# A change to a kernel

A Trainium2 kernel in raw Bass. Each change is traced through the code before it is run; then its result is given, and at the end why.

## The inputs

From the reference program:

~~~python
D_MODEL = 1024
BATCH = 1
SEQ = 512
DEPTH = 1
MIX_WIDTH = D_MODEL
CONV_WIDTH = MIX_WIDTH // 2
CONV_GROUPS = 8
CONV_K = 3
MLSTM_HEADS = 4
MLSTM_V_DIM = (MIX_WIDTH - CONV_WIDTH) // MLSTM_HEADS
MLSTM_QK_DIM = MLSTM_V_DIM // 2
CHUNK = 128
D_FF = 2816
FFN_RESIDUAL_SCALE = 0.5
EPS = 1e-6
NEG_INF = -1e30
IN_SIZES = (CONV_WIDTH, CONV_WIDTH, CONV_WIDTH,
            MLSTM_HEADS * MLSTM_QK_DIM, MLSTM_HEADS * MLSTM_QK_DIM,
            MLSTM_HEADS * MLSTM_V_DIM, MLSTM_HEADS * MLSTM_V_DIM,
            2 * MLSTM_HEADS, 2 * MLSTM_HEADS)
W_IN_COLS = sum(IN_SIZES)
N_HEADS = 16
HEAD_DIM = D_MODEL // N_HEADS
D_ATTN = N_HEADS * HEAD_DIM
BLOCK_Q = 128
SB_SCALE = HEAD_DIM ** -0.5
POOL_WINDOWS = (2, 4, 8, 16)
N_POOL_GROUPS = len(POOL_WINDOWS)
D_POOL = D_MODEL
POOL_GROUP_DIM = D_POOL // N_POOL_GROUPS
SPLITS = (D_ATTN, D_ATTN, D_ATTN, D_ATTN, D_POOL, D_POOL, D_MODEL, D_MODEL)
IN_COLS = sum(SPLITS)
_drawn_inputs = setup_inputs
def setup_inputs(seed=0):
    out = dict(first_inputs(seed))
    for name, value in second_inputs(seed + 1).items():
        if name != "x":
            out[name + "_2"] = value
    return out
def setup_inputs(seed=0):
    import zlib
    import numpy as np
    out = dict(_drawn_inputs(seed))
    spreads = {}
    factors = {'conv_b': 4.475,
     'gate_i_bias': 8.0,
     'mlstm_norm': 3.189,
     'norm_ffn2_post': 3.614,
     'norm_gain_2': 8.0,
     'b_ada_2': 8.0,
     'pool_scale_2': 8.0}
    for name, (base, spread) in spreads.items():
        noise = np.random.default_rng([zlib.crc32(name.encode()), seed]).standard_normal(out[name].shape)
        drawn = base * np.exp(spread * noise) if base else spread * noise
        out[name] = __import__('jax').numpy.asarray(drawn.astype(out[name].dtype))
    for name, factor in factors.items():
        out[name] = (out[name] * factor).astype(out[name].dtype)
    return out
~~~

## The kernel

This version passes the check below. Parts that the changes do not touch are left out, as marked.

~~~python
import concourse.bass as bass
from concourse import mybir
from contextlib import ExitStack
fp32 = mybir.dt.float32
f32r = mybir.dt.float32r
bf16 = mybir.dt.bfloat16
ALU = mybir.AluOpType
ACT = mybir.ActivationFunctionType
AX = mybir.AxisListType
P = 128
T = 512
TB = T // P
D = 1024
KD = D // P
FF = 2816
KF = FF // P
SLOT = 2048
CB = SLOT // KD
# ... lines 19 to 22 left out
COLS = slice(0, T // 2), slice(T // 2, T)
HEADS = 4
DK = 64
DV = 128
CONV = 512
QO, KO, VO, OO, GO = 3 * CONV, 3 * CONV + 256, 3 * CONV + 512, 3 * CONV + 1024, 3 * CONV + 1536
# ... lines 29 to 36 stand in the diff
S_MO = S_MIX + 12
S_F2I = S_MO + 4
S_F2O = S_F2I + NFI
S_ATT = S_F2O + NFO
# ... lines 41 to 66 left out
WORK = {}
for _, _, during in MIXER:
    for k in sorted(during):
        for step in during[k]:
# ... lines 71 to 76 stand in the diff
          10: [("PV", 0), ("T", 1, 0)], 12: [("T", 1, 1)], 13: [("T", 1, 2)], 15: [("T", 1, 3)]}
ATT_ACT = {0: [("v2",), ("Q", 0, 0), ("sum", 1), ("Q", 0, 1), ("hi", 0, 0), ("V",)], 1: [("Q", 0, 2)], 2: [("Q", 0, 3), ("gah",)],
           4: [("T", 0, 0), ("hi", 0, 1), ("Q", 1, 0)], 5: [("T", 0, 1)], 7: [("T", 0, 2), ("sz",), ("Q", 1, 1)],
# ... lines 80 to 86 left out
class Chain:
    def __init__(self, engine, sem):
        self.engine, self.sem, self.base, self.n, self.i, self.per = engine, sem, 0, 0, None, 0
    def enter(self, i, per, start=0):
        self.base, self.n, self.i, self.per = self.base + self.n - start * per, 0, i, per
    def leave(self, end):
        assert self.n == self.per, self.n
        self.base, self.n, self.i = self.base + end * self.per, 0, None
    def link(self, instruction):
        self.n += 1
        at = self.base + self.n
        if self.i is not None:
            at = self.i * self.per + at
        instruction.then_inc(self.sem, 1)
        self.engine.wait_ge(self.sem, at)
def program(nc, a, out):
    with ExitStack() as ctx:
        keep = ctx
        def sb(name, shape, dt=fp32, where=None):
            return (where or keep).enter_context(nc.sbuf_tensor(name, shape, dt))
        def sem(name):
            return ctx.enter_context(nc.semaphore(name))
        xT = sb("xT", [P, KD, T])
# ... lines 110 to 115 stand in the diff
        rstd = sb("rstd", [P, T])
# ... lines 117 to 119 left out
        tt = sb("tt", [P, 2, T])
# ... lines 121 to 128 left out
        par = sb("par", [P, P])
# ... lines 130 to 138 left out
        h7 = sb("h7", [P, T])
# ... lines 140 to 149 stand in the diff
            xtok = sb("xtok", [P, TB, D], where=phase)
        with ExitStack() as phase:
# ... lines 152 to 156 left out
        with ExitStack() as phase:
# ... lines 158 to 181 left out
            with ExitStack() as inner:
                k2m = sb("k2m", [P, 2, T], f32r, where=inner)
                q2m = sb("q2m", [P, 2, T], f32r, where=inner)
            yB = sb("yB", [P, 4, T], where=phase)
# ... lines 186 to 191 stand in the diff
            gah = sb("gah", [P, KD, T], f32r, where=phase)
# ... lines 193 to 218 left out
        ps = ctx.enter_context(nc.psum_tensor("ps", [P, 8, T], fp32))
        raw_full = [sem(f"raw_full{i}") for i in range(2)]
        hi_done, lo_done, hi_front = sem("hi_done"), sem("lo_done"), sem("hi_front")
        raw_first, hi_first, lo_first = sem("raw_first"), sem("hi_first"), sem("lo_first")
        slot_used = sem("slot_used")
# ... lines 224 to 227 left out
        x_ready = sem("x_ready")
        x_act = sem("x_act")
        x_odd = sem("x_odd")
        sq_done, acc_step, sum_done = sem("sq_done"), sem("acc_step"), sem("sum_done")
        var_done, rstd_done, rb_done = sem("var_done"), sem("rstd_done"), sem("rb_done")
        bank_done = sem("bank_done")
# ... lines 234 to 239 stand in the diff
        sc_done, ada_in, ada_step, ada_mm, mod_done = sem("sc_done"), sem("ada_in"), sem("ada_step"), sem("ada_mm"), sem("mod_done")
        act_self, dve_self, pool_self = sem("act_self"), sem("dve_self"), sem("pool_self")
# ... lines 242 to 270 left out
        def pcol(name, k):
            return par[:, col[name] + k:col[name] + k + 1]
# ... lines 273 to 292 left out
        R_F1, R_MO, R_F2, R_OUT = 0, NFO, NFO + 4, 2 * NFO + 4
# ... lines 294 to 299 left out
        X_DVE = 5
        FIRST, OTHER = slice(SLOT // 2, SLOT), slice(0, SLOT // 2)
        XB = {0: 0, 1: X_DVE, 2: X_DVE + 2, 3: X_DVE + 4, 4: X_DVE + 8}
        XO = {1: 0, 2: 6, 3: 12}
        ACC = {0: 0, 1: 6, 2: 10, 3: 12, 4: 16, 5: 18, 6: 24, 7: 27}
        NORM = {0: 0, 1: 1, 2: 3, 3: 4, 4: 6, 5: 7, 6: 8, 7: 9}
# ... lines 306 to 327 left out
        def gained_of(o, h, c):
            if o == 0:
                return hid[:, 8 + 4 * h + c // 2, COLS[c % 2]]
            return E[:, h, c // 2, COLS[c % 2]]
# ... lines 332 to 337 stand in the diff
        def _(sp):
            for b in range(TB):
                sp.dma_start(xtok[:, b, :], a["x"][0, b * P:(b + 1) * P, :]).then_inc(x_in[b], 16)
            load_vectors(sp, vectors[9:], par_in)
            def load(n, source):
                w = raw[n % 2][:, :].rearrange("p (k c) -> p k c", k=source.shape[1])
                sp.dma_start(w, source).then_inc(raw_full[n % 2], 16)
# ... lines 345 to 348 left out
            def ffn(base_in, w_in, base_out, w_out):
                if base_in:
                    sp.wait_ge(lo_done, base_in - 1)
                    load(base_in, w_in[:, :, 0:CB])
                else:
                    w = raw[0][:, :].rearrange("p (k c) -> p k c", k=KD)
                    sp.dma_start(w[:, KD // 2:KD, :], w_in[:, KD // 2:KD, 0:CB]).then_inc(raw_first, 16)
                    sp.dma_start(w[:, 0:KD // 2, :], w_in[:, 0:KD // 2, 0:CB]).then_inc(raw_full[0], 16)
# ... lines 357 to 369 stand in the diff
                        load(base_out + j, w_out[:, bass.ds(chunk[j], 2), :])
                sp.wait_ge(lo_done, base_out + NFO - 2)
                load(base_out + NFO - 1, w_out[:, 2 * (NFO - 1):2 * NFO, :])
            ffn(S_F1I, W1I, S_F1O, W1O)
            for j, (p, kind, _) in enumerate(MIXER):
                n = S_MIX + j
                sp.wait_ge(lo_done, n - 1)
# ... lines 377 to 414 left out
        landed = {}
# ... lines 416 to 418 left out
        def _(pool):
# ... lines 420 to 445 left out
            def add_squares(stage):
                for j in range(1, 7):
# ... lines 448 to 450 left out
                    nc.gpsimd.tensor_tensor(acc[:], sq[:, 0, :] if j == 1 else acc[:], sq[:, j % 2, :], ALU.add).then_inc(acc_step, 1)
            def add_residual(stage):
                for h in range(2):
                    for q in range(1, 4):
                        c = PAIR[q]
                        pool.wait_ge(t_done, 8 * T_OF[stage] + 4 * h + q + 1)
# ... lines 457 to 466 stand in the diff
                chain.link(nc.gpsimd.tensor_tensor(ada_raw[:, 0:4, :], ada_raw[:, 0:4, :], ada_raw[:, 4:8, :], ALU.add))
                chain.link(nc.gpsimd.tensor_tensor(ada_raw[:, 0:2, :], ada_raw[:, 0:2, :], ada_raw[:, 2:4, :], ALU.add))
# ... lines 469 to 475 stand in the diff
            add_residual(1)
            pool.wait_ge(slot_used, S_MIX)
# ... lines 478 to 484 left out
            for p in range(2):
                for u in range(4):
                    if p:
                        pool.wait_ge(E_done, u + 1)
# ... lines 489 to 494 stand in the diff
# ... lines 495 to 497 left out
            for j in range(1, KD, 2):
                k = ORDER[j]
                pool.wait_ge(t_done, 8 * T_OF[5] + j + 1)
                nc.gpsimd.tensor_tensor(xT[:, k, :], tt[:, j % 2, :], xT[:, k, :], ALU.add).then_inc(x_odd, 1)
# ... lines 502 to 512 left out
        def _(act):
            chain = Chain(act, act_self)
            load_vectors(act, vectors[:9], par_in)
            def hi(n, i=0):
                step = landed[n] - landed[n - 2] if n >= 2 else 16
                act.wait_ge(raw_full[n % 2], i * step + landed[n])
# ... lines 519 to 525 stand in the diff
                        target = sq6(j)
                    elif j >= 2:
                        act.wait_ge(acc_step, ACC[stage] + max(1, j - 2))
                    elif stage:
                        act.wait_ge(*((acc_step, ACC[stage]) if j == 0 else (sum_done, NORM[stage])))
                    if stage != 6:
# ... lines 532 to 537 stand in the diff
                nc.scalar.activation(part, part, ACT.Sqrt).then_inc(rstd_done, 1)
            def load_root(n):
                nc.scalar.activation(scrap[:, n:n + 1], zero1[:], ACT.Sqrt)
            def pre_norm(stage, pre, x_stage, shift=False):
                squares(stage, lambda j, k: act.wait_ge(*((x_ready, XB[x_stage] + j // 2 + 1) if j % 2 == 0 else (x_odd, XO[x_stage] + j // 2 + 1))))
# ... lines 543 to 608 left out
            def post_norm(stage, o, last):
                def ready(j, k):
                    if k == 7:
                        act.wait_ge(h7_done, o + 1)
                    else:
# ... lines 614 to 638 stand in the diff
                        unit(j + 2, i)
                hi(base_out + 10)
# ... lines 641 to 645 left out
            for j, k in list(enumerate(ORDER))[X_DVE:]:
                act.wait_ge(xt_mm, j + 1)
                nc.scalar.activation(xT[:, k, :], ps[:, k, :], ACT.Copy).then_inc(x_act, 1)
            act.wait_ge(raw_first, 16)
            nc.scalar.activation(wh[0][:, FIRST], raw[0][:, FIRST], ACT.Copy).then_inc(hi_first, 1)
            act.wait_ge(par_ready, 1)
            act.wait_ge(x_act, KD - X_DVE)
            def other_half():
                act.wait_ge(raw_full[0], landed[0])
# ... lines 655 to 661 stand in the diff
            def gates_hi():
# ... lines 663 to 670 left out
            def from_work(step, target, view=None):
                act.wait_ge(wk_mm, WORK[step])
                source = ps[:, 4 + WORK[step] % 2, :]
# ... lines 674 to 948 left out
        def _(dve):
            chain = Chain(dve, dve_self)
            def lo(n, i=0):
                dve.wait_ge(hi_done, i * 2 + (n + 1))
                nc.vector.tensor_tensor(wl[n % 2][:], raw[n % 2][:], wh[n % 2][:].bitcast(fp32), ALU.subtract).then_inc(lo_done, 1)
            def inverse(stage, bank, mean=None):
                dve.wait_ge(sum_done, NORM[stage] + 1)
                mean = r4[:] if mean is None else mean
                chain.link(nc.vector.tensor_scalar(mean, ps[:, bank, 0:T:P], 1.0 / D, EPS, ALU.mult, ALU.add))
                nc.vector.reciprocal(r4[:], mean).then_inc(var_done, 1)
            def variance(stage, bank, spread=True):
                inverse(stage, bank)
                dve.wait_ge(*((rb_done if spread else rstd_done), NORM[stage] + 1))
# ... lines 962 to 1071 left out
            def post_norm(stage, o, last, gain, x_stage):
# ... lines 1073 to 1092 left out
                for j in range(5, 8):
                    dve.wait_ge(sq_done, 8 * 6 + j + 1)
                    dve.wait_ge(*((sum_done, NORM[6]) if j == 5 else (acc_step, ACC[6] + j - 5)))
# ... lines 1096 to 1133 stand in the diff
                        unit(j + 2, i)
                lo(base_out + 10)
# ... lines 1136 to 1139 left out
            for j, k in enumerate(ORDER[:X_DVE]):
                dve.wait_ge(xt_mm, j + 1)
                nc.vector.tensor_copy(xT[:, k, :], ps[:, k, :]).then_inc(x_ready, 1)
                if j == 1:
                    dve.wait_ge(xt_mm, KD + 1)
                    chain.link(nc.vector.tensor_copy(par[:, 0:n_par], ps[:, 7, 0:n_par]))
                    for name in ("norm_ffn1_post", "norm_ffn2_post"):
                        cols = par[:, col[name]:col[name] + KD]
# ... lines 1148 to 1324 left out
            def att_step(step, r):
# ... lines 1326 to 1368 left out
                elif kind == "lo":
                    half = step[2]
# ... lines 1371 to 1378 left out
            def lo_half(n, half, i=0):
# ... lines 1380 to 1386 stand in the diff
                    part.then_inc(lo_done, 1)
# ... lines 1388 to 1530 left out
        def _(pe):
            def three(bank, w, m, start, stop, shared=False):
                nc.tensor.matmul(bank, w[0], m[0], start=start, stop=False, skip_group_check=shared)
                nc.tensor.matmul(bank, w[0], m[1], start=False, stop=False, skip_group_check=shared)
                return nc.tensor.matmul(bank, w[1], m[0], start=False, stop=stop, skip_group_check=shared)
# ... lines 1536 to 1553 left out
            def out_slot(n, i, moving, ready, first=False, blocks=range(KD), before=None):
                pe.wait_ge(lo_done, i * 2 + (n + 1))
                pe.wait_ge(rlo_done, ready)
                for kk in range(2):
                    for c in blocks:
                        if kk == 0 and before:
                            before(c)
                        at = slice(kk * D + c * P, kk * D + (c + 1) * P)
                        end = three(ps[:, c, :], (wh[n % 2][:, at], wl[n % 2][:, at]), (moving[0][:, kk, :], moving[1][:, kk, :]),
                                    first and kk == 0, False, shared=True)
                end.then_inc(slot_used, 1)
            def last_slot(n, moving, ready, o, stage, before=None, whole_bank=None):
                pe.wait_ge(lo_done, n + 1)
                pe.wait_ge(rlo_done, ready)
                for j, c in enumerate(ORDER):
                    for kk in range(2):
                        at = slice(kk * D + c * P, kk * D + (c + 1) * P)
                        end = three(ps[:, c, :], (wh[n % 2][:, at], wl[n % 2][:, at]), (moving[0][:, kk, :], moving[1][:, kk, :]),
                                    False, kk == 1, shared=True)
                    end.then_inc(bank_done if j < 7 else slot_used, 1)
                    if j >= 2 and whole_bank:
                        whole_bank(j - 2)
                before()
                sums(stage, 7)
                for j in (6, 7):
                    if whole_bank:
                        whole_bank(j)
# ... lines 1581 to 1633 left out
            def sums(stage, bank):
                for step in range(2):
# ... lines 1636 to 1639 left out
                    source = acc[:] if step == 0 else sq[:, 1, :]
# ... lines 1641 to 1643 left out
                last.then_inc(sum_done, 1)
            def spread(stage, bank):
                pe.wait_ge(rstd_done, NORM[stage] + 1)
                for b in range(TB):
# ... lines 1648 to 1663 stand in the diff
                        next_sums(1, 4)
# ... lines 1665 to 1668 left out
                def pair_halves():
# ... lines 1670 to 1672 left out
                    for h in range(2):
                        for j in range(KD):
                            pe.wait_ge(a_ready, READY[pre] + 8 * h + j + 1)
# ... lines 1676 to 1678 left out
                                half_sums(3, 5, 1)
# ... lines 1680 to 1686 stand in the diff
                                norm(j)
                            half_slot(base_in + 1, h, j, 2)
# ... lines 1689 to 1715 stand in the diff
                for k in ORDER:
# ... lines 1717 to 1720 left out
            pe.wait_ge(x_ready, 1)
# ... lines 1722 to 2021 left out
~~~

## The check

Each version is built for the chip and then run in the instruction-level simulator with its race detector on. The run must end, and the outputs must be finite and agree with the reference within bounds. A version can fail by a data race, a semaphore race, a deadlock, NaN or inf, wrong values, a read of memory that it has not written, or a refusal by the build. The simulator fills memory that was never written with NaN and refuses most reads of bytes that still belong to an earlier tile.

## Change 1, to the kernel above

~~~diff
--- before.py
+++ after.py
@@ -29,8 +29,10 @@
 PAIRS = 8
 WINDOWS = (2, 4, 8, 16)
 ZSCALE = 0.125
-NFI = 2 * FF // CB
+NFI = 2
 NFO = KF // 2
+NSP = NFO - 1
+SUBS = 14
 S_F1I = 0
 S_F1O = S_F1I + NFI
 S_MIX = S_F1O + NFO
@@ -71,6 +73,11 @@
             if step[0] in ("S", "cols", "vt", "hy"):
                 WORK[step] = len(WORK) + 1
 MIX_OUT = (0, 2, 3, 1)
+PRODUCTS = ("B11", "T1", "T2", "B22", "T3", "B21", "T4")
+T_SUMS = {"T1": 1, "T2": 2, "T3": 3, "T4": 4}
+S_READY = {"T1": 1, "T2": 2, "B22": 3, "T3": 4}
+OPENS = ("B11", "T1", "B21")
+BANK1, BANK2, BANK5 = (0, 1), 4, 5
 MIX_READ = {entry[:2]: n + 1 for n, entry in enumerate(MIXER)}
 ATT_PE = {0: [("Q", 0, 0), ("Q", 0, 1), ("PV", 1), ("V",)], 1: [("Q", 0, 2)], 2: [("Q", 0, 3)], 4: [("T", 0, 0), ("Q", 1, 0)],
           5: [("T", 0, 1)], 7: [("Q", 1, 1), ("T", 0, 2), ("Q", 1, 2)], 8: [("T", 0, 3)], 9: [("Q", 1, 3)],
@@ -110,6 +117,8 @@
         ah = sb("ah", [P, KD, T], f32r)
         al = sb("al", [P, KD, T], f32r)
         raw = [sb(f"raw{i}", [P, SLOT]) for i in range(2)]
+        with ExitStack() as inner:
+            t4 = sb("t4", [P, 2, 2, SLOT], where=inner)
         wh = [sb(f"wh{i}", [P, SLOT], f32r) for i in range(2)]
         wl = [sb(f"wl{i}", [P, SLOT], f32r) for i in range(2)]
         sq = sb("sq", [P, 2, T])
@@ -140,10 +149,11 @@
         room = sb("room", [P, 32])
         with ExitStack() as phase:
             hid = sb("hid", [P, KF, T], where=phase)
-            sg = sb("sg", [P, 2, T], where=phase)
-            gt = sb("gt", [P, 2, T], where=phase)
-            rh = sb("rh", [P, 2, 2, T], f32r, where=phase)
-            rl = sb("rl", [P, 2, 2, T], f32r, where=phase)
+            up1 = sb("up1", [P, 2, T // 2], where=phase)
+            gate1 = sb("gate1", [P, 2, T // 2], where=phase)
+            gate2 = sb("gate2", [P, 2, T // 2], where=phase)
+            sh = sb("sh", [P, 3, KD // 2, T // 2], f32r, where=phase)
+            sl = sb("sl", [P, 3, KD // 2, T // 2], f32r, where=phase)
             ada_raw = sb("ada_raw", [P, KD, P], where=phase)
             ada = sb("ada", [P, 3 * D], where=phase)
         with ExitStack() as phase:
@@ -186,6 +196,9 @@
         dt_, dg = h7, acc[:].rearrange("p (b t) -> p b t", t=P)
         y_unit = yA[:, 0:2, :], yB[:, 0:2, :], yA[:, 2:4, :], yB[:, 2:4, :]
         rsq = sq[:, 0, :]
+        sg, gt = hid[:, 18:20, :], hid[:, 20:22, :]
+        t1 = tt[:].rearrange("p (j k) t -> p (j k t)", j=2).rearrange("p (k c) -> p k c", c=CB)
+        t2 = sq[:].rearrange("p (j k) t -> p (j k t)", j=2).rearrange("p (k c) -> p k c", c=CB)
         zrow, lrow = E[:, 0, 0, :], E[:, 0, 1, :]
         frow, brow, crow = E[0:64, 0, 2, :], E[0:64, 0, 3, :], E[0:64, 1, 0, :]
         with ExitStack() as phase:
@@ -234,6 +247,10 @@
         gt_done, ut_done = sem("gt_done"), sem("ut_done")
         t_done, ah_done, a_ready = sem("t_done"), sem("ah_done"), sem("a_ready")
         silu_done, hid_ready = sem("silu_done"), sem("hid_ready")
+        raw_block = {name: sem(f"raw_{name}") for name in ("B11", "B12", "B21", "B22")}
+        t_sum, sub_hi, sub_lo, sub_used = sem("t_sum"), sem("sub_hi"), sem("sub_lo"), sem("sub_used")
+        xg_done, s_sum, s_hi, s_ready = sem("xg_done"), sem("s_sum"), sem("s_hi"), sem("s_ready")
+        copied, joined, gate_ready, gate_silu, half_done = sem("copied"), sem("joined"), sem("gate_ready"), sem("gate_silu"), sem("half_done")
         rhi_done, rlo_done = sem("rhi_done"), sem("rlo_done")
         h7_done = sem("h7_done")
         ev_done, rs_done = sem("ev_done"), sem("rs_done")
@@ -332,6 +349,37 @@
         def gained_pair(o, h, q):
             c = PAIR[q]
             return by_pair(hid[:, 8 + 4 * h + c // 2, :] if o == 0 else E[:, h, c // 2, :])
+        BASE_IN = S_F1I, S_F2I
+        def rh(j):
+            return ah[:, 2 * (j % 2):2 * (j % 2) + 2, :]
+        def rl(j):
+            return al[:, 2 * (j % 2):2 * (j % 2) + 2, :]
+        def xg(k):
+            return hid[:, k + 2 if k < KD // 2 else k + 8, :]
+        def xg_quarter(h, half):
+            return hid[:, (2, 12)[half]:(6, 16)[half], COLS[h]]
+        def raw_of(f, name):
+            tile = raw[(BASE_IN[f] + (name[2] == "1")) % 2]
+            at = (int(name[1]) - 1) * SLOT // 2
+            return tile[:, at:at + SLOT // 2].rearrange("p (k c) -> p k c", c=CB)
+        def block_of(tiles, f, s):
+            b = (s - 1) % 7
+            return tiles[(BASE_IN[f] + b // 4) % 2][:, b % 4 * 512:(b % 4 + 1) * 512].rearrange("p (k c) -> p k c", c=P)
+        def t4_of(f, nb):
+            return t4[:, nb, (BASE_IN[f] + 1) % 2, 3 * 512:4 * 512].rearrange("p (k c) -> p k c", c=P)
+        def weight_of(f, name, nb):
+            if name == "T4":
+                return t4_of(f, nb)
+            tile = {"T1": t1, "T2": t2}[name] if name in ("T1", "T2") else raw_of(f, "B12" if name == "T3" else name)
+            return tile[:, :, nb * P:(nb + 1) * P]
+        def moving_of(name):
+            low, high = slice(0, KD // 2), slice(KD // 2, KD)
+            if name in ("B11", "T2"):
+                return ah[:, low, COLS[name == "T2"]], al[:, low, COLS[name == "T2"]]
+            if name in ("B21", "T4"):
+                return ah[:, high, COLS[name == "T4"]], al[:, high, COLS[name == "T4"]]
+            n = {"T1": 0, "T3": 1, "B22": 2}[name]
+            return sh[:, n, :, :], sl[:, n, :, :]
         spare = nc.dram_tensor("spare", (64, T), fp32, kind="Internal").ap()
         block = ctx.enter_context(nc.Block())
         @block.sync
@@ -357,13 +405,36 @@
                 if base_in:
                     sp.wait_ge(lo_done, base_in)
                 load(base_in + 1, w_in[:, :, FF:FF + CB])
-                with sp.Fori(1, NFI // 2) as i:
-                    gate, up = sp.snap(i * CB), sp.snap(i * CB + FF)
-                    sp.wait_ge(lo_done, i * 2 + (base_in - 1))
-                    load(base_in, w_in[:, :, bass.ds(gate, CB)])
-                    sp.wait_ge(lo_done, i * 2 + base_in)
-                    load(base_in + 1, w_in[:, :, bass.ds(up, CB)])
-                with sp.Fori(0, NFO // 2) as i:
+                f = 1 if base_in else 0
+                def block(name, at):
+                    row = (int(name[1]) - 1) * (KD // 2)
+                    sp.dma_start(raw_of(f, name), w_in[:, row:row + KD // 2, at]).then_inc(raw_block[name], 16)
+                def pair_blocks(i, par):
+                    before = f * NSP + par - 1
+                    up, gate = sp.snap(i * 2 * CB + ((par + 1) * CB + FF)), sp.snap(i * 2 * CB + (par + 1) * CB)
+                    sp.wait_ge(sub_lo, i * 2 * SUBS + (SUBS * before + 4))
+                    block("B11", bass.ds(up, CB))
+                    sp.wait_ge(sub_lo, i * 2 * SUBS + (SUBS * before + 10))
+                    block("B12", bass.ds(gate, CB))
+                    block("B22", bass.ds(gate, CB))
+                    sp.wait_ge(sub_lo, i * 2 * SUBS + (SUBS * before + 14))
+                    block("B21", bass.ds(up, CB))
+                sp.wait_ge(lo_done, base_in + 1)
+                block("B12", slice(CB, 2 * CB))
+                block("B22", slice(CB, 2 * CB))
+                sp.wait_ge(lo_done, base_in + 2)
+                block("B11", slice(FF + CB, FF + 2 * CB))
+                block("B21", slice(FF + CB, FF + 2 * CB))
+                pair_blocks(0, 1)
+                with sp.Fori(1, NSP // 2) as i:
+                    for par in range(2):
+                        pair_blocks(i, par)
+                end = (f + 1) * NSP
+                sp.wait_ge(sub_lo, SUBS * (end - 1) + 10)
+                load(base_out, w_out[:, 0:2, :])
+                sp.wait_ge(sub_lo, SUBS * end)
+                load(base_out + 1, w_out[:, 2:4, :])
+                with sp.Fori(1, NFO // 2) as i:
                     chunk = [sp.snap(i * 4), sp.snap(i * 4 + 2)]
                     for j in range(2):
                         sp.wait_ge(lo_done, i * 2 + (base_out + j - 1))
@@ -457,10 +528,31 @@
                         nc.gpsimd.tensor_tensor(xT[:, c:c + 2, COLS[h]], by_pair(tt[:, q % 2, :]), xT[:, c:c + 2, COLS[h]],
                                                 ALU.add).then_inc(x_odd, 1)
             add_squares(0)
-            pool.wait_ge(sc_done, 1)
-            with pool.Fori(0, 3 * KD) as j:
-                chain.enter(j, 3)
+            def weight_sums(f, i, par, first=False):
+                n = f * NSP + par
+                for name in ("B11", "B12"):
+                    pool.wait_ge(raw_block[name], i * 32 + 16 * (n + 1))
+                if first and f:
+                    pool.wait_ge(x_ready, XB[2] + 2)
+                nc.gpsimd.tensor_tensor(t1, raw_of(f, "B12"), raw_of(f, "B11"), ALU.subtract).then_inc(t_sum, 1)
+                pool.wait_ge(raw_block["B22"], i * 32 + 16 * (n + 1))
+                pool.wait_ge(t_sum, i * 10 + (5 * n + 1))
+                if first and not f:
+                    pool.wait_ge(sum_done, NORM[0] + 1)
+                nc.gpsimd.tensor_tensor(t2, raw_of(f, "B22"), t1, ALU.subtract).then_inc(t_sum, 1)
+                nc.gpsimd.tensor_tensor(raw_of(f, "B12"), raw_of(f, "B22"), raw_of(f, "B12"), ALU.subtract).then_inc(t_sum, 1)
+                pool.wait_ge(raw_block["B21"], i * 32 + 16 * (n + 1))
+                pool.wait_ge(t_sum, i * 10 + (5 * n + 2))
+                if first:
+                    pool.wait_ge(slot_used, BASE_IN[f] + 2)
+                else:
+                    pool.wait_ge(sub_lo, i * 2 * SUBS + SUBS * n)
+                for nb in range(2):
+                    cols = slice(nb * P, (nb + 1) * P)
+                    nc.gpsimd.tensor_tensor(t4_of(f, nb), raw_of(f, "B21")[:, :, cols], t2[:, :, cols], ALU.subtract).then_inc(t_sum, 1)
+            def ada_load(j):
                 pool.dma_start(ada_raw[:, :, :], WAD[:, :, bass.ds(j * P, P)]).then_inc(ada_in, 16)
+            def ada_sums(j):
                 pool.wait_ge(ada_in, j * 16 + 16)
                 chain.link(nc.gpsimd.tensor_tensor(ada_raw[:, :, :], ada_raw[:, :, :],
                                                    sc[:, :].unsqueeze(2).to_broadcast([P, KD, P]), ALU.mult))
@@ -469,7 +561,25 @@
                 nc.gpsimd.tensor_tensor(ada[:, bass.ds(j * P, P)], ada_raw[:, 0, :], ada_raw[:, 1, :],
                                         ALU.add).then_inc(ada_step, 1)
                 pool.wait_ge(ada_step, j + 1)
-            chain.leave(3 * KD)
+            ada_load(0)
+            pool.wait_ge(sc_done, 1)
+            for par in range(2):
+                weight_sums(0, 0, par, first=par == 0)
+                ada_sums(par)
+                ada_load(par + 1)
+            with pool.Fori(1, NSP // 2) as i:
+                chain.enter(i, 6, 1)
+                for par in range(2):
+                    weight_sums(0, i, par)
+                    ada_sums(pool.snap(i * 2 + par))
+                    ada_load(pool.snap(i * 2 + (par + 1)))
+            chain.leave(NSP // 2 - 1)
+            with pool.Fori(0, 3 * KD - 1 - NSP) as j:
+                chain.enter(j, 3)
+                ada_sums(pool.snap(j + NSP))
+                ada_load(pool.snap(j + (NSP + 1)))
+            chain.leave(3 * KD - 1 - NSP)
+            ada_sums(3 * KD - 1)
             pool.wait_ge(rlo_done, 2)
             nc.gpsimd.memset(gh[:].bitcast(fp32), 0.0)
             nc.gpsimd.memset(gl[:].bitcast(fp32), 0.0).then_inc(gpad, 1)
@@ -489,6 +599,11 @@
                     row = 32 * (u % 2) + 2 * p + u // 2
                     pool.dma_start(Mb[:, u, :], spare[row:row + 1, :].partition_broadcast(P)).then_inc(row_in[u], 16)
             add_residual(3)
+            for par in range(2):
+                weight_sums(1, 0, par, first=par == 0)
+            with pool.Fori(1, NSP // 2) as i:
+                for par in range(2):
+                    weight_sums(1, i, par)
             pool.wait_ge(slot_used, S_ATT)
             nc.gpsimd.memset(vph[:].bitcast(fp32), 0.0)
             nc.gpsimd.memset(kl[:].bitcast(fp32), 0.0)
@@ -519,7 +634,7 @@
                 if n >= 2:
                     act.wait_ge(slot_used, i * 2 + (n - 1))
                 nc.scalar.activation(wh[n % 2][:], raw[n % 2][:], ACT.Copy).then_inc(hi_done, 1)
-            def squares(stage, ready, banks=False):
+            def squares(stage, ready, banks=False, behind=None):
                 for j, k in enumerate(ORDER):
                     ready(j, k)
                     if stage == 6:
@@ -532,6 +647,8 @@
                         target = sq[:, j % 2, :]
                     source = xT[:, k, :] if not banks else ps[:, k, :] if k < 7 else h7[:]
                     nc.scalar.activation(target, source, ACT.Square).then_inc(sq_done, 1)
+                    if behind:
+                        behind(j)
             def root(stage, h=None):
                 act.wait_ge(var_done, NORM[stage] + (h or 0) + 1)
                 part = r4[:] if h is None else r4[:, 2 * h:2 * h + 2]
@@ -614,25 +731,100 @@
                         act.wait_ge(*whole(o, last, j))
                 squares(stage, ready, banks=True)
                 root(stage)
+            def gained_x(f, k):
+                nc.scalar.activation(xg(k), xT[:, k, :], ACT.Copy, scale=pcol(("norm_ffn1_pre", "norm_ffn2_pre")[f], k)).then_inc(xg_done, 1)
             def ffn(f, stage, base_in, base_out, first):
                 def unit(j, i=0):
                     act.wait_ge(hid_ready, i * 2 + (f * NFO + j + 1))
                     if j >= 2:
                         act.wait_ge(slot_used, i * 2 + (base_out + j - 1))
-                    nc.scalar.activation(rh[:, j % 2, :, :], hid[:, bass.ds(i * 4 + 2 * j, 2), :], ACT.Copy).then_inc(rhi_done, 1)
-                def pair(i, units=()):
-                    hi(base_in + 2, i)
-                    if isinstance(i, int) and i == 0:
-                        root(stage)
-                    for j in units:
-                        unit(j)
-                    act.wait_ge(gt_done, i + (f * NFO + 1))
-                    nc.scalar.activation(sg[:], gt[:], ACT.Silu).then_inc(silu_done, 1)
-                    hi(base_in + 3, i)
-                pair(0)
-                with act.Fori(1, NFO - 1) as i:
-                    pair(i)
-                pair(NFO - 1, (0, 1))
+                    else:
+                        act.wait_ge(sub_used, SUBS * ((f + 1) * NSP - 1) + 6)
+                    nc.scalar.activation(rh(j), hid[:, bass.ds(i * 4 + 2 * j, 2), :], ACT.Copy).then_inc(rhi_done, 1)
+                def sub(s, i, n):
+                    n, q = n + (s - 1) // SUBS, (s - 1) % SUBS
+                    name, nb = PRODUCTS[q // 2], q % 2
+                    if name in T_SUMS:
+                        act.wait_ge(t_sum, i * 10 + (5 * n + T_SUMS[name] + (nb if name == "T4" else 0)))
+                    else:
+                        act.wait_ge(raw_block[name], i * 32 + 16 * (n + 1))
+                    nc.scalar.activation(block_of(wh, f, s), weight_of(f, name, nb), ACT.Copy).then_inc(sub_hi, 1)
+                def first_sub(s):
+                    act.wait_ge(slot_used, base_in + (1 if s <= 4 else 2))
+                    sub(s, 0, f * NSP)
+                def moving_sum(target, source):
+                    act.wait_ge(s_sum, 4 * f + {"S1": 1, "S3": 2, "S2": 3, "S4": 4}[source])
+                    at = {"S1": xg_quarter(1, 1), "S3": xg_quarter(1, 0), "S2": xg_quarter(0, 0), "S4": xg_quarter(0, 1)}[source]
+                    nc.scalar.activation(target, at, ACT.Copy).then_inc(s_hi, 1)
+                def gate(h, i, n, par):
+                    act.wait_ge(gate_ready, i * 4 + (2 * n + h + 1))
+                    nc.scalar.activation(hid[:, bass.ds(i * 4 + (2 * par + 2), 2), COLS[h]], (gate1, gate2)[h][:], ACT.Silu).then_inc(gate_silu, 1)
+                def pair(i, par, during, final=False):
+                    n = f * NSP + par
+                    if final:
+                        i, par, n = 0, NSP - 1, (f + 1) * NSP - 1
+                    def used(s):
+                        act.wait_ge(sub_used, i * 2 * SUBS + (SUBS * n + s))
+                    for k in range(7):
+                        if not final or 2 * k + 8 <= SUBS:
+                            used(2 * k + 1)
+                            sub(2 * k + 8, i, n)
+                        if k < 3:
+                            used(2 * k + 2)
+                            if k == 0:
+                                if n or not isinstance(i, int) or i:
+                                    act.wait_ge(half_done, i * 2 + n)
+                                source, target = ps[:, BANK1[par % 2], :], up1
+                            elif k == 1:
+                                source, target = ps[:, BANK5, :], gate2
+                            else:
+                                source, target = ps[:, BANK1[par % 2], :], gate1
+                            nc.scalar.activation(target[:], source.rearrange("p (c t) -> p c t", c=2), ACT.Copy).then_inc(copied, 1)
+                        if not final or 2 * k + 9 <= SUBS:
+                            used(2 * k + 2)
+                            sub(2 * k + 9, i, n)
+                        if k in (4, 5):
+                            gate(k - 4, i, n, par)
+                        if during:
+                            during(k)
+                def behind_first(k):
+                    if k == 3:
+                        act.wait_ge(gt_done, f + 1)
+                        nc.scalar.activation(sg, gt, ACT.Silu).then_inc(silu_done, 1)
+                def before_out(k):
+                    half = (slice(0, SLOT // 2), slice(SLOT // 2, SLOT))
+                    if k in (3, 4):
+                        unit(k - 3)
+                    if k in (4, 5):
+                        n = base_out
+                        act.wait_ge(raw_full[n % 2], landed[n])
+                        act.wait_ge(slot_used, n - 1)
+                        act.wait_ge(sub_used, SUBS * ((f + 1) * NSP - 1) + (9, 11)[k - 4])
+                        nc.scalar.activation(wh[n % 2][:, half[k - 4]], raw[n % 2][:, half[k - 4]], ACT.Copy).then_inc(hi_front if k == 4 else hi_done, 1)
+                if f:
+                    for k in range(KD):
+                        gained_x(f, k)
+                first_sub(1)
+                first_sub(2)
+                root(stage)
+                moving_sum(sh[:, 0, :, :], "S1")
+                first_sub(3)
+                first_sub(4)
+                moving_sum(sh[:, 2, :, :], "S4")
+                moving_sum(sh[:, 1, :, :], "S3")
+                act.wait_ge(slot_used, base_in + 2)
+                moving_sum(ah[:, 0:KD // 2, COLS[1]], "S2")
+                for s in range(5, 8):
+                    first_sub(s)
+                pair(0, 0, behind_first)
+                pair(0, 1, None)
+                with act.Fori(1, NSP // 2 - 1) as i:
+                    pair(i, 0, None)
+                    pair(i, 1, None)
+                pair(NSP // 2 - 1, 0, None)
+                pair(0, 0, before_out, final=True)
+                act.wait_ge(sub_used, SUBS * (f + 1) * NSP)
+                hi(base_out + 1)
                 with act.Fori(0, 4) as i:
                     for j in range(2):
                         hi(base_out + j + 2, i)
@@ -655,7 +847,7 @@
                 nc.scalar.activation(wh[0][:, OTHER], raw[0][:, OTHER], ACT.Copy).then_inc(hi_done, 1)
             scaled_hi("norm_ffn1_pre", between=other_half)
             hi(1)
-            squares(0, lambda j, k: None)
+            squares(0, lambda j, k: None, behind=lambda j: gained_x(0, j))
             nc.scalar.activation(sc[:], par[:, col["c_2"]:col["c_2"] + KD], ACT.Silu).then_inc(sc_done, 1)
             act.wait_ge(const_done, 1)
             load_root(3)
@@ -1096,38 +1288,123 @@
                     nc.vector.tensor_tensor(acc[:], sq6(4) if j == 5 else acc[:], sq6(j), ALU.add).then_inc(acc_step, 1)
             def ffn(f, stage, base_in, base_out, first):
                 r2 = rstd[:].unsqueeze(1).to_broadcast([P, 2, T])
+                r_half = [rstd[:, COLS[h]].unsqueeze(1).to_broadcast([P, 2, T // 2]) for h in range(2)]
                 def unit(j, i=0):
                     dve.wait_ge(rhi_done, i * 2 + ((R_F1, R_F2)[f] + j + 1))
-                    nc.vector.tensor_tensor(rl[:, j % 2, :, :], hid[:, bass.ds(i * 4 + 2 * j, 2), :],
-                                            rh[:, j % 2, :, :].bitcast(fp32), ALU.subtract).then_inc(rlo_done, 1)
-                def pair(i, units=()):
-                    initial = isinstance(i, int) and i == 0
-                    if initial and f:
-                        inverse(stage, 4)
-                    lo(base_in + 2, i)
-                    if initial:
-                        if f:
-                            dve.wait_ge(rb_done, NORM[stage] + 1)
-                        else:
-                            variance(stage, 4)
-                        chain.link(nc.vector.tensor_copy(rstd[:], ps[:, 4, :]))
-                    else:
-                        dve.wait_ge(hid_ready, i + f * NFO)
-                    dve.wait_ge(slot_used, i * 2 + (base_in + 1))
-                    gate = ps[:, 6:8, :] if isinstance(i, int) and i == 0 else ps[:, 0:2, :]
-                    nc.vector.tensor_tensor(gt[:], gate, r2, ALU.mult).then_inc(gt_done, 1)
-                    for j in units:
-                        unit(j)
-                    dve.wait_ge(silu_done, i + (f * NFO + 1))
-                    dve.wait_ge(slot_used, i * 2 + (base_in + 2))
-                    nc.vector.tensor_tensor(gt[:], sg[:], ps[:, 2:4, :], ALU.mult).then_inc(ut_done, 1)
-                    dve.wait_ge(ut_done, i + (f * NFO + 1))
-                    nc.vector.tensor_tensor(hid[:, bass.ds(i * 2, 2), :], gt[:], r2, ALU.mult).then_inc(hid_ready, 1)
-                    lo(base_in + 3, i)
-                pair(0)
-                with dve.Fori(1, NFO - 1) as i:
-                    pair(i)
-                pair(NFO - 1, (0, 1))
+                    nc.vector.tensor_tensor(rl(j), hid[:, bass.ds(i * 4 + 2 * j, 2), :], rh(j).bitcast(fp32), ALU.subtract).then_inc(rlo_done, 1)
+                def sub(s, i, n):
+                    dve.wait_ge(sub_hi, i * 2 * SUBS + (SUBS * n + s))
+                    q = (s - 1) % SUBS
+                    nc.vector.tensor_tensor(block_of(wl, f, s), weight_of(f, PRODUCTS[q // 2], q % 2), block_of(wh, f, s).bitcast(fp32),
+                                            ALU.subtract).then_inc(sub_lo, 1)
+                def moving_low(low, high, source, n):
+                    dve.wait_ge(s_hi, 4 * f + n)
+                    nc.vector.tensor_tensor(low, source, high.bitcast(fp32), ALU.subtract).then_inc(s_ready, 1)
+                def finish(i, n, par):
+                    dve.wait_ge(sub_used, i * 2 * SUBS + SUBS * (n + 1))
+                    dve.wait_ge(half_done, i * 2 + (n + 1))
+                    gate = hid[:, bass.ds(i * 4 + (2 * par + 2), 2), COLS[1]]
+                    nc.vector.tensor_tensor(gate, ps[:, BANK1[par % 2], :].rearrange("p (c t) -> p c t", c=2), gate, ALU.mult).then_inc(hid_ready, 1)
+                def pair(i, par, during, final=False):
+                    n = f * NSP + par
+                    if final:
+                        i, par, n = 0, NSP - 1, (f + 1) * NSP - 1
+                    def next_sub(s):
+                        if not final or s <= SUBS:
+                            sub(s, i, n)
+                    def used(s):
+                        dve.wait_ge(sub_used, i * 2 * SUBS + (SUBS * n + s))
+                    def join(tile, bank, order):
+                        nc.vector.tensor_tensor(tile[:], ps[:, bank, :].rearrange("p (c t) -> p c t", c=2), tile[:], ALU.add).then_inc(joined, 1)
+                    one, two = (hid[:, bass.ds(i * 4 + (2 * par + 2), 2), COLS[h]] for h in range(2))
+                    if n % NSP or not isinstance(i, int) or i:
+                        finish(i, n - 1, par - 1)
+                    for k in range(4):
+                        next_sub(2 * k + 8)
+                        next_sub(2 * k + 9)
+                        if during:
+                            during(k)
+                    used(8)
+                    dve.wait_ge(copied, i * 6 + (3 * n + 3))
+                    join(gate1, BANK5, 1)
+                    next_sub(16)
+                    dve.wait_ge(joined, i * 6 + (3 * n + 1))
+                    nc.vector.tensor_tensor(gate1[:], gate1[:], r_half[0], ALU.mult).then_inc(gate_ready, 1)
+                    next_sub(17)
+                    if during:
+                        during(4)
+                    used(10)
+                    join(gate2, BANK1[par % 2], 2)
+                    next_sub(18)
+                    dve.wait_ge(joined, i * 6 + (3 * n + 2))
+                    nc.vector.tensor_tensor(gate2[:], gate2[:], r_half[1], ALU.mult).then_inc(gate_ready, 1)
+                    dve.wait_ge(gate_silu, i * 4 + (2 * n + 1))
+                    nc.vector.tensor_tensor(one, one, r_half[0], ALU.mult)
+                    next_sub(19)
+                    if during:
+                        during(5)
+                    used(12)
+                    join(up1, BANK2, 3)
+                    next_sub(20)
+                    dve.wait_ge(gate_silu, i * 4 + (2 * n + 2))
+                    nc.vector.tensor_tensor(two, two, r_half[1], ALU.mult)
+                    dve.wait_ge(joined, i * 6 + (3 * n + 3))
+                    nc.vector.tensor_tensor(one, one, up1[:], ALU.mult).then_inc(half_done, 1)
+                    next_sub(21)
+                def behind_first(k):
+                    if k == 1:
+                        dve.wait_ge(slot_used, base_in + 1)
+                        nc.vector.tensor_tensor(gt, ps[:, 6:8, :], r2, ALU.mult).then_inc(gt_done, 1)
+                    elif k == 3:
+                        dve.wait_ge(silu_done, f + 1)
+                        dve.wait_ge(slot_used, base_in + 2)
+                        nc.vector.tensor_tensor(gt, sg, ps[:, 2:4, :], ALU.mult).then_inc(ut_done, 1)
+                    elif k == 4:
+                        dve.wait_ge(ut_done, f + 1)
+                        nc.vector.tensor_tensor(hid[:, 0:2, :], gt, r2, ALU.mult).then_inc(hid_ready, 1)
+                def before_out(k):
+                    half = (slice(0, SLOT // 2), slice(SLOT // 2, SLOT))
+                    if k == 3:
+                        unit(0)
+                    elif k in (4, 5):
+                        n = base_out
+                        dve.wait_ge(*((hi_front, f + 1) if k == 4 else (hi_done, n + 1)))
+                        part = nc.vector.tensor_tensor(wl[n % 2][:, half[k - 4]], raw[n % 2][:, half[k - 4]],
+                                                       wh[n % 2][:, half[k - 4]].bitcast(fp32), ALU.subtract)
+                        if k == 5:
+                            part.then_inc(lo_done, 1)
+                dve.wait_ge(xg_done, KD * (f + 1))
+                x11, x12, x21, x22 = xg_quarter(0, 0), xg_quarter(0, 1), xg_quarter(1, 0), xg_quarter(1, 1)
+                nc.vector.tensor_tensor(x22, x21, x22, ALU.add).then_inc(s_sum, 1)
+                nc.vector.tensor_tensor(x21, x11, x21, ALU.subtract).then_inc(s_sum, 1)
+                dve.wait_ge(s_sum, 4 * f + 1)
+                nc.vector.tensor_tensor(x11, x22, x11, ALU.subtract).then_inc(s_sum, 1)
+                inverse(stage, 4)
+                dve.wait_ge(s_sum, 4 * f + 3)
+                nc.vector.tensor_tensor(x12, x12, x11, ALU.subtract).then_inc(s_sum, 1)
+                sub(1, 0, f * NSP)
+                sub(2, 0, f * NSP)
+                dve.wait_ge(rb_done, NORM[stage] + 1)
+                chain.link(nc.vector.tensor_copy(rstd[:], ps[:, 4, :]))
+                moving_low(sl[:, 0, :, :], sh[:, 0, :, :], x22, 1)
+                sub(3, 0, f * NSP)
+                sub(4, 0, f * NSP)
+                moving_low(al[:, 0:KD // 2, COLS[1]], ah[:, 0:KD // 2, COLS[1]], x11, 4)
+                sub(5, 0, f * NSP)
+                sub(6, 0, f * NSP)
+                moving_low(sl[:, 2, :, :], sh[:, 2, :, :], x12, 2)
+                sub(7, 0, f * NSP)
+                moving_low(sl[:, 1, :, :], sh[:, 1, :, :], x21, 3)
+                pair(0, 0, behind_first)
+                pair(0, 1, None)
+                with dve.Fori(1, NSP // 2 - 1) as i:
+                    pair(i, 0, None)
+                    pair(i, 1, None)
+                pair(NSP // 2 - 1, 0, None)
+                pair(0, 0, before_out, final=True)
+                finish(0, (f + 1) * NSP - 1, NSP - 1)
+                unit(1)
+                lo(base_out + 1)
                 with dve.Fori(0, 4) as i:
                     for j in range(2):
                         lo(base_out + j + 2, i)
@@ -1380,7 +1657,7 @@
                 if half:
                     dve.wait_ge(hi_done, i * 2 + (n + 1))
                 else:
-                    dve.wait_ge(hi_front, i * 2 + (n - S_ATT - 2))
+                    dve.wait_ge(hi_front, i * 2 + (n - S_ATT))
                 at = (OTHER, FIRST)[half]
                 part = nc.vector.tensor_tensor(wl[n % 2][:, at], raw[n % 2][:, at], wh[n % 2][:, at].bitcast(fp32), ALU.subtract)
                 if half:
@@ -1648,16 +1925,27 @@
                     last = nc.tensor.transpose(ps[:, bank, b * P:(b + 1) * P], r4[:, b:b + 1].to_broadcast([P, P]), ident[:])
                 last.then_inc(rb_done, 1)
             def ffn(f, pre, stage, base_in, base_out, o):
-                def pair(i):
-                    first = isinstance(i, int) and i == 0
-                    if not first:
-                        pe.wait_ge(gt_done, i + f * NFO)
-                        in_slot(base_in, i, 0, (ah, al))
-                    else:
-                        in_slot(base_in, 0, 6, (ah, al), ready=pre, halves=True)
-                    if f or not first:
-                        pe.wait_ge(ut_done, i + f * NFO)
-                    in_slot(base_in + 1, i, 2, (ah, al), steps=norm if first else None)
+                def pair():
+                    in_slot(base_in, 0, 6, (ah, al), ready=pre, halves=True)
+                    in_slot(base_in + 1, 0, 2, (ah, al), steps=norm)
+                def products(i, par):
+                    n = f * NSP + par
+                    for q, name in enumerate(PRODUCTS):
+                        bank = {"T1": BANK5, "B22": BANK5, "B21": BANK2}.get(name, BANK1[par])
+                        if name in S_READY:
+                            pe.wait_ge(s_ready, 4 * f + S_READY[name])
+                        if name in ("T2", "B22", "T3"):
+                            pe.wait_ge(copied, i * 6 + (3 * n + ("T2", "B22", "T3").index(name) + 1))
+                        elif name in ("B21", "T4"):
+                            pe.wait_ge(joined, i * 6 + (3 * n + ("B21", "T4").index(name) + 1))
+                        high, low = moving_of(name)
+                        for nb in range(2):
+                            s = 2 * q + nb + 1
+                            pe.wait_ge(sub_lo, i * 2 * SUBS + (SUBS * n + s))
+                            for k in range(KD // 2):
+                                last = three(ps[:, bank, COLS[nb]], (block_of(wh, f, s)[:, k, :], block_of(wl, f, s)[:, k, :]), (high[:, k, :], low[:, k, :]),
+                                             name in OPENS and nb == 0 and k == 0, k == KD // 2 - 1, shared=True)
+                            last.then_inc(sub_used, 1)
                 def norm(k):
                     if f and k == 3:
                         pe.wait_ge(acc_step, ACC[4] + 2)
@@ -1680,7 +1968,7 @@
                         if h == 0:
                             half_spread(3, 5, 1)
                             pe.wait_ge(ev_done, 8 * 1 + 8)
-                            pe.wait_ge(ut_done, NFO)
+                            pe.wait_ge(ut_done, 1)
                             pe.wait_ge(lo_done, base_in + 2)
                         for j in range(KD):
                             if h:
@@ -1689,27 +1977,32 @@
                 if f:
                     pair_halves()
                 else:
-                    pair(0)
-                with pe.Fori(1, NFO) as i:
-                    pair(i)
+                    pair()
+                with pe.Fori(0, NSP // 2) as i:
+                    products(i, 0)
+                    products(i, 1)
                 def unit(j, i=0, **more):
-                    out_slot(base_out + j, i, (rh[:, j % 2, :, :], rl[:, j % 2, :, :]), i * 2 + ((R_F1, R_F2)[f] + j + 1), **more)
+                    out_slot(base_out + j, i, (rh(j), rl(j)), i * 2 + ((R_F1, R_F2)[f] + j + 1), **more)
                 def free(c):
-                    if c == 0:
-                        pe.wait_ge(gt_done, (f + 1) * NFO)
-                    if c == 2:
-                        pe.wait_ge(ut_done, (f + 1) * NFO)
-                unit(0, first=True, blocks=[4, 5, 6, 7, 0, 1, 2, 3], before=free)
+                    if c == 6:
+                        pe.wait_ge(gt_done, f + 1)
+                    elif c == 2:
+                        pe.wait_ge(ut_done, f + 1)
+                    elif c == BANK2:
+                        pe.wait_ge(joined, 3 * (f + 1) * NSP)
+                    elif c == BANK1[1]:
+                        pe.wait_ge(hid_ready, (f + 1) * NFO)
+                unit(0, first=True, blocks=[6, 7, 2, 3, 0, 5, 4, 1], before=free)
                 with pe.Fori(0, 4) as i:
                     unit(1, i)
                     unit(2, i)
                 unit(9)
                 if f:
-                    last_slot(base_out + 10, (rh[:, 0, :, :], rl[:, 0, :, :]), R_F2 + 11, o, stage + 1,
+                    last_slot(base_out + 10, (rh(0), rl(0)), R_F2 + 11, o, stage + 1,
                               lambda: pe.wait_ge(h7_done, o + 1))
                     spread(stage + 1, 7)
                 else:
-                    last_halves(base_out + 10, (rh[:, 0, :, :], rl[:, 0, :, :]), R_F1 + 11, o, stage + 1)
+                    last_halves(base_out + 10, (rh(0), rl(0)), R_F1 + 11, o, stage + 1)
             pe.wait_ge(const_done, 1)
             for b in range(TB):
                 pe.wait_ge(x_in[b], 16)
~~~

### Trace

1. Hunks in order.
- Constants: NFI 22 to 2, NSP = 10, SUBS = 14, product names, banks 0/1, 4, 5.
- `t4` (32 KiB) is laid under `wh`/`wl`. The phase loses sg, gt, rh, rl and gains up1, gate1, gate2, sh, sl. sg and gt become hid[18:22], t1 lies in tt, t2 in sq.
- New semaphores and view helpers.
- SP: block loads through `raw_block`.
- Pool: `weight_sums`, and the ada loop split into `ada_load`/`ada_sums` with new `chain.enter`/`leave` calls.
- ACT: `behind`, `gained_x`, `sub`, `gate`, `pair`, `before_out`. DVE: the matching `sub`, joins, `finish`.
- The attention `hi_front` wait is raised by 2. PE: `products`, new out-slot bank order, rh/rl as slices of ah/al.

2. Is the algebra right? DVE forms S1 = x21+x22, S3 = x11-x21, S2 = S1-x11, S4 = x12-S2. Pool forms T1 = B12-B11, T2 = B22-T1, T3 = B22-B12 and B21-T2. Bank 1 holds P1, then P1+P6, then +P7, then the T4 product. gate1 = (P1+P6)+(P5+P3), gate2 = P5+(P1+P6+P7), up1 = P1+P2. These are the four Winograd outputs, with the sign of T4 folded in. The count orders agree: ACT waits s_sum 1, 4, 2, 3, DVE waits s_hi 1, 4, 2, 3, and S_READY is T1, T2, B22, T3.

3. PSUM. Only the first matmul of B11, T1 and B21 starts. As the Trainium skill's PSUM page says, that clears the whole bank's bits, so nb = 1 overwrites in COLS[1]. T2 waits copied 3n+1, B22 3n+2, T3 3n+3, B21 joined 3n+1, T4 joined 3n+2. B11 of pair n reopens a bank read by finish(n-2). DVE does that at the head of pair n-1, before joined 3(n-1)+1, for which PE has waited. No bank is shared in time.

4. Weight blocks. Block s reuses block s-7: `used(2k+1)` precedes `sub(2k+8)`, and `used(2k+2)` precedes `sub(2k+9)`. b runs 0..6, so quarter 3 of tile BASE+1 is free for t4. Pool waits slot_used BASE+2 first, then sub_lo 14n. In the final pair, base_out takes the tile of b = 0..3 after used 9 and 11. These are s = 8, 9 and s = 10, 11.

5. Raw loads. B11 for pair n waits sub_lo 14(n-1)+4, B12/B22 +10, B21 +14. At i = 1, par 0 the up column is FF+3*CB, which is n = 2. At i = 4, par 1 it is FF+10*CB, ending at FF+2816. raw_block is waited at 16(n+1), 48 for n = 2. All agree.

6. t1 and t2 lie in tt and sq. For f = 0, t2 waits `sum_done, NORM[0] + 1`. For f = 1, t1 waits x_ready 9, but nothing printed guards sq against the stage 4 squares. Where those squares go in the halved norm is in lines left out, so this stays undecided.

7. Out units. rh(0) and rh(1) overlay ah[0:4]. Its last readers are B11 and T2, s up to 6, and `unit` waits `sub_used ... + 6`. hid_ready totals 1+10 = 11 = NFO, which the bank 1 wait expects. hi_front gains one count per ffn, two in all, matching n - S_ATT.

8. The Pool chain, by hand. `link` raises pool_self by one and waits on base+n, plus i*per in a loop. `ada_sums` has three links: the mult, the 4-wide add and the 2-wide add. Take `pool_self` = b before it: `ada_sums(0)` and (1) add six links, with waits up to b+6. `chain.enter(i, 6, 1)` sets base = b+6-6 = b.
- i = 1: waits are b+7..b+12, correct.
- i = 4, last of `Fori(1, NSP // 2)` = Fori(1, 5): waits are b+25..b+30, correct. pool_self ends at b+30.

9. What does `chain.leave(NSP // 2 - 1)` set? `leave` computes base + end*per = b + 4*6 = b+24. Is `end` a trip count or the loop's stop? `enter` already subtracted start*per, so base refers to i = 0, and the count after the loop is base + stop*per = b+30. The removed call `leave(3 * KD)` cannot tell them apart, because its loop began at 0. Fori's stop is exclusive: the old Fori(1, NFO - 1) is followed by pair(NFO - 1). Thus base is 6 short.

10. Follow it on. `chain.enter(j, 3)` keeps base b+24. At j = 0 the mult writes ada_raw and raises pool_self to b+31 on completion, but the wait is for b+25, already met by b+30. The next add reads ada_raw[:, 0:4] and [:, 4:8] with no effective wait on the mult. The second link waits b+26 and the third b+27, also met. At j = 12 the lag is still six: waits b+61..b+63 against increments b+67..b+69. `leave(13)` gives b+63 while the count is b+69, so ada_sums(23) lags too.

11. Does something else order these? `ada_in` orders only the DMA before the mult, and `ada_step` is raised by the fourth instruction and waited on after it. Between mult and adds there is only the chain. The GPSIMD page says completion gates what waits on the semaphore and does not hold back the next Pool instruction. Each partition does stay on one core, so the stale-byte case shown there (another core's partitions) is not this one, and values may come out right. Yet nothing synchronises the write with the read, and a race detector looks at exactly that.

12. Is a hang possible from it? The waits are too low, never too high, so the Pool queue runs on. DVE's unincremented `one` and `two` mults are each followed by a wait on a later DVE increment, so they are covered by in-order completion.

13. Weighing: the short base after the first ada loop leaves the read-after-write on ada_raw unordered on every schedule. The sq question in step 6 comes later and is only possible. Both would show as a data race. The expected failure is the detector reporting Pool's access to ada_raw at the first trip of the 13-trip loop.

Verdict before the run: it fails with a data race (chance of passing: 7 in 100).

### Result

The version failed with a data race.

~~~text
RaceCondition: Single-core race (core 0)
READ(ada_raw) without proper synchronization with prior op WRITE(ada_raw) which is Pool instruction #160, but this READ is only synchronized with Pool instructions through #158.
Prior Instruction I-705 :  PL TensorTensor wait:S[ada_in]>=R[Pool_tmp_702] out=[dt.float32@ada_raw_set:[[1024, 128], [1, 1024]]] in=[dt.float32@ada_raw_set:[[1024, 128], [1, 1024]], dt.float32@sc_set:[[8, 128], [1, 8], [0, 128]]] op=AluOpType.mult  update:S[pool_self]++1
Current Instruction I-711 :  PL TensorTensor wait:S[pool_self]>=R[Pool_tmp_708] out=[dt.float32@ada_raw_set:[[1024, 128], [1, 512]]] in=[dt.float32@ada_raw_set:[[1024, 128], [1, 512]], dt.float32@ada_raw_set+512:[[1024, 128], [1, 512]]] op=AluOpType.add  update:S[pool_self]++1
~~~

## Trying a fix

Steps 9 and 10 found it: the READ by the 4-wide add, I-711, follows the mult, I-705 (Pool #160), but its `pool_self` wait is six short, and the READ is synchronized only through #158. `leave` needs `NSP // 2`, the exclusive stop, since `enter(i, 6, 1)` already rebased to trip 0.

~~~diff
--- before.py
+++ after.py
@@ -574,5 +574,5 @@
                     ada_sums(pool.snap(i * 2 + par))
                     ada_load(pool.snap(i * 2 + (par + 1)))
-            chain.leave(NSP // 2 - 1)
+            chain.leave(NSP // 2)
             with pool.Fori(0, 3 * KD - 1 - NSP) as j:
                 chain.enter(j, 3)
~~~

The base becomes b+30, so the 13-trip loop waits b+31 to b+69 and `ada_sums(3 * KD - 1)` waits b+70 to b+72, each the count just raised. No wait exceeds its increments, so no new hang arises. No space changes. The other printed `leave` starts from 0 and is right. The main risk is a hidden fault, such as `t2` in `sq` for f = 1, which rests on left-out lines. Chance of passing: 68 in 100.

The patched version failed with a data race.

~~~text
RaceCondition: Single-core race (core 0)
WRITE(tt) without proper synchronization with prior op READ(tt) which is Pool instruction #254, but this WRITE is only synchronized with Pool instructions through #253.
Prior Instruction I-789 :  PL TensorTensor wait:S[t_done]>=15 out=[dt.float32@xT_set+256:[[4096, 128], [512, 2], [1, 256]]] in=[dt.float32@tt_set:[[1024, 128], [1, 512]], dt.float32@xT_set+256:[[4096, 128], [512, 2], [1, 256]]] op=AluOpType.add  update:S[x_odd]++1
Current Instruction I-795 :  PL TensorTensor wait:S[x_ready]>=9 out=[dt.float32@tt_set:[[1024, 128], [1, 1024]]] in=[dt.float32@raw1_set:[[2048, 128], [1, 1024]], dt.float32@raw0_set:[[2048, 128], [1, 1024]]] op=AluOpType.subtract  update:S[t_sum]++1
~~~

### A second try, on top of the first

The first fault is gone; one that it hid now shows. The READ(tt), I-789, is `add_residual(3)` at h = 1, q = 2: `t_done` 15 is 8+4+2+1. The WRITE(tt), I-795, is the second ffn's `t1`, which the change laid over `tt`. It waits only `x_ready` 9, DVE's count, and by the message the WRITE is synchronized only through Pool #253. The add #254 and the one for q = 3 stay unordered, since Pool completes nothing by program order. Both raise `x_odd`: 2 calls of 6 make 12, which is `XO[3]`, so that wait supplies the missing order. `t2` over `sq` has likely the same slip: only f = 0 waits `sum_done`. The stage 4 count is `NORM[4]` + 1 = 7, so the guard is extended to f = 1.

~~~diff
--- before.py
+++ after.py
@@ -535,9 +535,10 @@
                 if first and f:
                     pool.wait_ge(x_ready, XB[2] + 2)
+                    pool.wait_ge(x_odd, XO[3])
                 nc.gpsimd.tensor_tensor(t1, raw_of(f, "B12"), raw_of(f, "B11"), ALU.subtract).then_inc(t_sum, 1)
                 pool.wait_ge(raw_block["B22"], i * 32 + 16 * (n + 1))
                 pool.wait_ge(t_sum, i * 10 + (5 * n + 1))
-                if first and not f:
-                    pool.wait_ge(sum_done, NORM[0] + 1)
+                if first:
+                    pool.wait_ge(sum_done, NORM[4 * f] + 1)
                 nc.gpsimd.tensor_tensor(t2, raw_of(f, "B22"), t1, ALU.subtract).then_inc(t_sum, 1)
                 nc.gpsimd.tensor_tensor(raw_of(f, "B12"), raw_of(f, "B22"), raw_of(f, "B12"), ALU.subtract).then_inc(t_sum, 1)
~~~

Pool has issued all 12 `x_odd` increments before the new wait, so it must end and covers both residual reads of `tt`. DVE waits the same `sum_done` 7 in `inverse` before any block of the second ffn, so it likely needs nothing from Pool's sums and brings no deadlock. The risks are stage 4 lines left out and a further hidden fault in the attention's or the ffn's later reuse. Chance of passing: 66 in 100.

The patched version passed the check.

The run confirms the base after `leave` and the missing order on `tt`; the patched version was not run on a chip. The `leave` line and the `x_odd` wait cure both reported races. The wait on `sum_done` for f = 1 adds order that no message asked for: it rests on left-out lines, and no run tested it alone. "It waits only `x_ready` 9" leaves out the waits on `raw_block` for B11 and B12 just before it; by the message, none of these waits brings order past #253. "completes nothing by program order" is too strong: each core takes its share of the instructions in order, but the next Pool instruction is not held back until all cores have completed the one before.

## Why change 1 failed

A base after a loop has to count every increment made, so `leave` takes the exclusive stop whenever `enter` has already rebased to trip 0. The removed `chain.leave(3 * KD)` met this because its loop began at 0, where stop and trip count are equal.

The second race has its own rule. A wait on another engine's count orders Pool's earlier reads only as far as that engine was itself ordered after them. `x_ready` counts DVE's share of the residual, and nothing in it has to follow Pool's last two adds. Pool's own `x_odd` count is raised by those adds. Before the change Pool wrote nothing into `tt` at this place, so its reads there needed no such wait.

Chip harm is unclear in both. The Trainium skill's GPSIMD Engine Reference does not let completion hold back the next Pool instruction, but its measured stale read crosses cores, and here each partition stays on one core.

The trace in hindsight. The forecast was right about the first failure. Steps 8 to 10 decided it and hold, and step 11's expectation of the detector is borne out: it objects to a same-engine write and read. Step 6 looked for the next fault in `sq` and did not ask about Pool's own `add_residual(3)` reads of `tt`; the second run reported that pair, and the patched version orders it with `x_odd`. Whether `sq` needed a guard is not shown, since the patched version guards it as well.

To carry over. When a helper carries semaphore counts across a loop that no longer starts at zero, compute the base after the loop from enter, leave and the exclusive stop, and compare it with the increments really made. When a buffer is laid over another, also list the same engine's own earlier reads and writes of those bytes, and check that the waits before the new write cover each of them.
